# A change to a kernel

A Trainium2 kernel in raw Bass for eight cores. Each change is traced through the code before it is run; then its result is given, and at the end why.

## The inputs

From the reference program:

~~~python
D_MODEL = 1024
BATCH = 8
SEQ = 2048
DEPTH = 2
HEAD_DIM = 64
HEADS_PER_GROUP = 4
DILATION_PATTERNS = ((128, 1), (512, 4), (2048, 16))
N_DIL_GROUPS = len(DILATION_PATTERNS)
N_ATTN_HEADS = N_DIL_GROUPS * HEADS_PER_GROUP
ATTN_WIDTH = N_ATTN_HEADS * HEAD_DIM
ATTN_OUT_WIDTH = HEADS_PER_GROUP * HEAD_DIM
POOL_WINDOWS = (2, 4, 8, 16)
POOL_GROUP_WIDTH = 128
POOL_WIDTH = len(POOL_WINDOWS) * POOL_GROUP_WIDTH
N_BRANCHES = 2
IN_WIDTH = 3 * ATTN_WIDTH + POOL_WIDTH + N_BRANCHES * D_MODEL
N_BUCKETS = 32
MAX_DISTANCE = 1024
N_EXPERT_GROUPS = 8
EXPERTS_PER_GROUP = 8
N_EXPERTS = N_EXPERT_GROUPS * EXPERTS_PER_GROUP
TOP_K_IN_GROUP = 2
D_EXPERT = 512
MOE_BLOCK = 128
EPS = 1e-6
NEG_INF = -1e30
def setup_inputs(seed: int = 0) -> dict:
    key = jax.random.key(seed)
    ks = jax.random.split(key, 16)
    f32 = jnp.float32
    nrm = lambda k, shape, fan_in: jax.random.normal(k, shape, f32) * (fan_in ** -0.5)
    return {
        "x": jax.random.normal(ks[0], (BATCH, SEQ, D_MODEL), f32),
        "rel_bias": jax.random.normal(ks[1], (N_BUCKETS, N_ATTN_HEADS), f32) * 0.3,
        "norm_mix_g": 1.0 + 0.02 * jax.random.normal(ks[2], (DEPTH, D_MODEL), f32),
        "w_in": nrm(ks[3], (DEPTH, D_MODEL, IN_WIDTH), D_MODEL),
        "pool_w": nrm(ks[4], (DEPTH, len(POOL_WINDOWS), POOL_GROUP_WIDTH, POOL_GROUP_WIDTH), POOL_GROUP_WIDTH),
        "pool_scale": 1.0 + 0.1 * jax.random.normal(ks[5], (DEPTH, POOL_WIDTH), f32),
        "w_proj_attn": nrm(ks[6], (DEPTH, ATTN_OUT_WIDTH, D_MODEL), ATTN_OUT_WIDTH),
        "w_proj_pool": nrm(ks[7], (DEPTH, POOL_WIDTH, D_MODEL), POOL_WIDTH),
        "w_out": nrm(ks[8], (DEPTH, D_MODEL, D_MODEL), D_MODEL),
        "norm_ffn_g": 1.0 + 0.02 * jax.random.normal(ks[9], (DEPTH, D_MODEL), f32),
        "w_router_group": nrm(ks[10], (DEPTH, D_MODEL, N_EXPERT_GROUPS), D_MODEL),
        "w_router_expert": nrm(ks[11], (DEPTH, N_EXPERT_GROUPS, D_MODEL, EXPERTS_PER_GROUP), D_MODEL),
        "w_gate_e": nrm(ks[12], (DEPTH, N_EXPERTS, D_MODEL, D_EXPERT), D_MODEL),
        "w_up_e": nrm(ks[13], (DEPTH, N_EXPERTS, D_MODEL, D_EXPERT), D_MODEL),
        "w_down_e": nrm(ks[14], (DEPTH, N_EXPERTS, D_EXPERT, D_MODEL), D_EXPERT),
        "norm_final_g": 1.0 + 0.02 * jax.random.normal(ks[15], (D_MODEL,), f32),
    }
~~~

## The kernel

This version passes the check below. Parts that the changes do not touch are left out, as marked.

~~~python
import math
import numpy as np
import concourse.bass as bass
import concourse.mybir as mybir
from concourse.bass_utils import run_bass_kernel_spmd
F32 = mybir.dt.float32
BF16 = mybir.dt.bfloat16
I32 = mybir.dt.int32
ALU = mybir.AluOpType
AF = mybir.ActivationFunctionType
AX = mybir.AxisListType
S_ = 2048
D = 1024
# ... lines 14 to 18 left out
GROUPS = ((16, 8), (4, 4), (1, 0))
POOLW = (2, 4, 8, 16)
UORDER = (2, 3, 1, 0)
# ... lines 22 to 25 left out
CASTX = [ex for ex in range(64) if ex % 4 == 1]
def slot_head(s):
    return 2 * (s % 2) + s // 2
OW = 264
def tok_slice(dil, sub, pos, n):
    st = sub + dil * pos
    return slice(st, st + dil * (n - 1) + 1, dil)
def unit_of(gi, i):
    dil = GROUPS[gi][0]
    nblk = 16 // dil
    sub, blk = i // nblk, i % nblk
    lo = max(0, 128 * blk - 64)
    hi = min(128 * nblk, 128 * blk + 192)
    return dil, sub, blk, lo, hi - lo, lo - (128 * blk - 64)
def key_chunks(gi, i):
    dil, sub, blk, lo, n, _ = unit_of(gi, i)
    nblk = 16 // dil
    if nblk == 1:
        return [(sub, 128)]
    first = 64 if blk == 0 else 128
    return [(sub * (nblk + 1) + blk, first), (sub * (nblk + 1) + blk + 1, n - first)]
def value_tiles(gi):
    dil = GROUPS[gi][0]
    nblk = 16 // dil
    if nblk == 1:
        return [(sub, 0, 128) for sub in range(dil)]
    tiles = []
    for sub in range(dil):
        for j in range(nblk + 1):
            lo, hi = max(0, 128 * j - 64), min(128 * nblk, 128 * j + 64)
            tiles.append((sub, lo, hi - lo))
    return tiles
def first_steps():
    return [("qk", 0, s) for s in range(16)], [("v", 0, j) for j in range(len(value_tiles(0)))]
def unit_steps(gi, i):
    if gi < 2:
        nv = len(value_tiles(gi + 1))
        return ([("v", gi + 1, j) for j in range(i * nv // 16, (i + 1) * nv // 16)], [("qk", gi + 1, i)])
    before = {5: [("m", 2, 0)], 6: [("m", 2, 1)], 7: [("m", 2, 2)], 8: [("m", 3, 0)], 9: [("m", 2, 3), ("ot", 0, 0)],
              10: [("m", 3, 1)], 11: [("m", 3, 2)], 12: [("m", 3, 3), ("m", 1, 0)], 13: [("m", 1, 1), ("ot", 0, 1)],
              14: [("m", 1, 2)], 15: [("m", 1, 3)]}
    return before.get(i, []), [("u", UORDER[i // 4], i % 4)]
def last_steps():
    return [("ot", 0, 2), ("m", 0, 0), ("m", 0, 1), ("m", 0, 2), ("m", 0, 3), ("ot", 0, 3)]
def step_engine(st):
    if st[0] == "v" or (st[0] == "qk" and st[1] > 0 and st[2] % 4 >= 2):
# ... lines 72 to 76 left out
    for gi in range(3):
# ... lines 78 to 89 left out
def build():
    nc = bass.Bass("TRN2", target_bir_lowering=False)
    dt = lambda name, shape, d=F32, kind="ExternalInput": nc.dram_tensor(name, shape, d, kind=kind).ap()
    x_d = dt("x", [S_, D])
    w_in_d = dt("w_in", [2, D, INW])
    pool_w_d = dt("pool_w", [2, 4, 128, 128])
    w_pa_d = dt("w_proj_attn", [2, 256, D])
    w_pp_d = dt("w_proj_pool", [2, 512, D])
    w_out_d = dt("w_out", [2, D, D])
    wr_d = dt("wr", [2, D, 72])
    wg_d = dt("w_gate_e", [2, 64, D, 512])
    wu_d = dt("w_up_e", [2, 64, D, 512])
    wd_d = dt("w_down_e", [2, 64, 512, D])
    gvec_d = dt("gvec", [128, 5, D])
# ... lines 104 to 106 left out
    xt_d = dt("xt_scr", [S_, D], BF16, kind="Internal")
    y2_d = dt("y2_scr", [2 * S_, D], BF16, kind="Internal")
    hA_d = dt("hA_scr", [S_, D], kind="Internal")
    hB_d = dt("hB_scr", [S_, D], kind="Internal")
    og_d = dt("og_scr", [2, S_, OW], kind="Internal")
    wc_d = dt("wc_scr", [3 * len(CASTX), 128, 4096], BF16, kind="Internal")
    out_d = dt("out", [S_, D], kind="ExternalOutput")
    sems = {}
    def sem(name):
        if name not in sems:
            sems[name] = nc.alloc_semaphore(name)
        return sems[name]
    base = (nc.sbuf_base + 63) // 64 * 64
    def at(name, shape, d, off):
        return nc.alloc_sbuf_tensor_at(name, shape, d, offset=base + off)
    cf = at("cf", [128, C_N], F32, 0)
    gvA = at("gvA", [128, D], F32, 2752)
    gvB = at("gvB", [128, D], F32, 6848)
# ... lines 125 to 131 left out
    root = at("root", [128, NT], F32, 17664)
    eps = at("eps", [128, 1], F32, 17728)
    root2 = at("root2", [128, NT], F32, 17792)
    X0 = 18944
    xnT = at("xnT", [128, 8, S_], BF16, X0)
    A0 = X0 + 32768
    N0 = A0 + 105056
    hx = [at("hx%d" % i, [128, D], F32, N0 + 4096 * i) for i in range(4)]
    yt = [at("yt%d" % i, [128, 2, D], BF16, N0 + 16384 + 4096 * i) for i in range(3)]
    xnb = [at("xnb%d" % i, [128, D], BF16, N0 + 28672 + 2048 * i) for i in range(2)]
    junk = [at("junk%d" % i, [128, D], BF16, N0 + 32768 + 2048 * i) for i in range(2)]
    ob = [at("ob%d" % i, [128, D], F32, A0 + 4096 * i) for i in range(2)]
    wq = [at("wq%d" % i, [128, 8, 3, 256], BF16, A0 + 12288 * i) for i in range(2)]
    qT = [at("qT%d" % i, [128, 2, S_], BF16, A0 + (51200, 24576)[i]) for i in range(2)]
    kT = [at("kT%d" % i, [128, 2, S_], BF16, A0 + (59392, 32768)[i]) for i in range(2)]
    vt = [at("vt%d" % i, [128, (17, 20)[i], 256], BF16, A0 + (67584, 40960)[i]) for i in range(2)]
# ... lines 148 to 164 stand in the diff
    ptm = at("ptm", [128, 4, 3, 4], F32, M0 + 448)
    wtm = at("wtm", [128, 4, 3, 4], F32, M0 + 640)
    Dm = at("Dm", [128, 4, 4], F32, M0 + 832)
    rDm = at("rDm", [128, 4, 4], F32, M0 + 896)
# ... lines 169 to 183 stand in the diff
    xf2 = [at("xf%d" % i, [128, D], F32, A0 + 135776 + 4096 * i) for i in range(2)]
    xfT2 = [at("xfT%d" % i, [128, 8, 128], F32, A0 + 143968 + 4096 * i) for i in range(2)]
    xtb = [at("xtb%d" % i, [128, D], BF16, A0 + 152160 + 2048 * i) for i in range(2)]
    lgA = at("lgA", [128, NT, 72], F32, 208192)
    TL0 = 161984
    emA = at("emA", [128, NT, 64], F32, TL0)
    em2A = at("em2A", [128, NT, 64], F32, TL0 + 4096)
    t64A = at("t64A", [128, NT, 64], F32, TL0 + 8192)
    csA = at("csA", [128, NT, 64], F32, TL0 + 12288)
    ohr = [at("ohr%d" % k, [128, NT, 128], F32, TL0 + 8192 * k) for k in range(2)]
    ohgA = at("ohgA", [128, NT, 8], F32, TL0 + 16384)
    t8A = at("t8A", [128, NT, 8], F32, TL0 + 16896)
    R1 = TL0 + 17408
    oh1A = at("oh1A", [128, NT, 64], F32, R1)
    oh2A = at("oh2A", [128, NT, 64], F32, R1 + 4096)
    ohEA = at("ohEA", [128, NT, 64], F32, R1 + 8192)
# ... lines 200 to 225 left out
    xe = [at("xe%d" % i, [128, D], BF16, W0 + 131072 + 2048 * i) for i in range(4)]
# ... lines 227 to 229 left out
    ye = [at("ye%d" % i, [128, D], BF16, E0 + 10240 + 2048 * i) for i in range(3)]
# ... lines 231 to 271 left out
    def steps_done(e, l, st):
        e.wait_ge(sem("step"), l * NSTEP + STEP_NO[st] + 1)
# ... lines 274 to 286 left out
    def pe_step(e, l, st):
# ... lines 288 to 292 left out
        if what == "qk":
# ... lines 294 to 300 left out
        elif what == "v":
            if g > 0 and s == 0:
                e.wait_ge(sem("wq%d" % (g % 2)), wq_loaded(l, g))
            sub, pos, m = value_tiles(g)[s]
            tsl = tok_slice(GROUPS[g][0], sub, pos, m)
            for c in range(8):
                t = e.matmul(out=pj[0:m, 0:256], lhsT=xnT[:, c, tsl], rhs=wq[g % 2][:, c, 2, :], start=(c == 0), stop=(c == 7))
        elif what == "u":
            if n == STEP_NO[("u", UORDER[0], 0)]:
# ... lines 310 to 316 left out
        else:
            e.wait_ge(sem("merged"), (l * 4 + s) * 2 + 2)
            for c in range(2):
                for t4 in range(4):
                    t = e.transpose(out=Tb[n % 2][:, c * 4 + t4, :], in_=om[:, t4, c * 128:(c + 1) * 128], identity=identb[:])
        t.then_inc(sem("step"), 1)
    def sc_view(U, b):
        return B[2 * (U % 2) + b][:].rearrange("p (j n) -> p j n", j=2)
    def pe_scores(e, l, gi, i):
        U = (l * 3 + gi) * 16 + i
        dil, sub, blk, lo, n, _ = unit_of(gi, i)
        if i == 0:
            step_out(e, l, STEP_NO[("qk", gi, 13)])
            step_out(e, l, STEP_NO[("qk", gi, 15)])
        if U % 48 >= 2:
            e.wait_ge(sem("biased"), 2 * (U - 1))
        qsl, ksl = tok_slice(dil, sub, 128 * blk, 128), tok_slice(dil, sub, lo, n)
# ... lines 334 to 362 left out
    def pe_mixer(e, l):
        qk, v = first_steps()
        if l > 0:
            pe_ysum(e, l, 0)
        for tt in range(NT):
# ... lines 368 to 375 left out
            if tt >= 5:
                pe_step(e, l, qk[tt - 5])
        for st in qk[11:] + v:
            pe_step(e, l, st)
        for gi in range(3):
# ... lines 381 to 384 left out
                    pe_scores(e, l, gi, i + 1)
                for st in before:
                    pe_step(e, l, st)
                pe_ptrans(e, l, gi, i)
                for st in after:
                    pe_step(e, l, st)
                pe_pv(e, l, gi, i)
        for st in last_steps():
            pe_step(e, l, st)
    def pe_logits(e, l, tt):
        X = l * NT + tt
        e.wait_ge(sem("xfT_act"), X + 1)
        e.wait_ge(sem("xfT_dve"), X + 1)
        if tt == 0:
            e.wait_ge(sem("wr"), 16 * (l + 1))
        for c in range(8):
# ... lines 401 to 409 stand in the diff
            if n < 32:
                e.wait_ge(sem("wga%d" % (dc // 2)), 32 * (l + 1))
                for j in range(2):
                    if n > 0:
                        e.wait_ge(sem("gate_s%d" % j), G)
                    for c in range(8):
                        t = e.matmul(out=B[j][:], lhsT=wga[dc // 2][:, c, j, wsl], rhs=xnT[:, c, tsl], start=(c == 0), stop=(c == 7))
                    t.then_inc(sem("gate_g%d" % j), 1)
            if tt is not None:
                e.wait_ge(sem("xf"), l * NT + tt + 1)
                if tt > 0:
                    e.wait_ge(sem("logit_out"), l * NT + tt)
                    e.wait_ge(sem("xfT_dve"), l * NT + tt)
                for half in range(2):
                    for c4 in range(4):
                        c = half * 4 + c4
                        t = e.transpose(out=Bx[half][:, c4 * 128:(c4 + 1) * 128], in_=xf2[tt % 2][:, c * 128:(c + 1) * 128],
                                        identity=ident)
                    t.then_inc(sem("xf_tp"), 1)
            if 0 <= w < 32:
                if w == 0:
                    e.wait_ge(sem("wo"), 16 * (l + 1))
# ... lines 432 to 434 left out
                for c in range(8):
                    t = e.matmul(out=B[4 + w % 2][:], lhsT=yT[w // 8 % 2][:, c, w % 8 // 2 * 128:w % 8 // 2 * 128 + 128],
                                 rhs=wo[:, c, w % 2 * 512:w % 2 * 512 + 512], start=(c == 0), stop=(c == 7))
                t.then_inc(sem("wo_mm"), 1)
            if n < 32:
                if n == 0:
                    e.wait_ge(sem("wpa"), 32 * (l + 1))
                    e.wait_ge(sem("wpp"), 16 * (l + 1))
                if n > 0:
                    e.wait_ge(sem("gate_t1"), G)
                for c in range(2):
                    t = e.matmul(out=B[2][:], lhsT=wpa[:, c, csl], rhs=oT[:, c, tsl], start=(c == 0), stop=(c == 1))
# ... lines 447 to 449 left out
            if n < 32:
                if n > 0:
                    e.wait_ge(sem("gate_t2"), G)
                for g in range(4):
                    t = e.matmul(out=B[3][:], lhsT=wpp[:, g, csl], rhs=mixedT[:, g, tsl], start=(g == 0), stop=(g == 3))
                t.then_inc(sem("gate_pb"), 1)
    def pe_assign(e, l):
# ... lines 457 to 459 left out
        for half in range(2):
            for t8 in range(8):
                tt = half * 8 + t8
                o = B[half][:, t8 * 64:(t8 + 1) * 64]
# ... lines 464 to 494 left out
        X = l * NBLK + i
# ... lines 496 to 548 left out
            e.wait_ge(sem("ssq"), n * NT + tt - 1)
        e.activation(out=junk[tt % 2][:], in_=hx[tt % 4][:], func=AF.Square, scale=0.03125,
                     accum_out=ssq[:, tt:tt + 1]).then_inc(sem("ssq"), 1)
        e.wait_ge(sem("ssq"), n * NT + tt + 1)
        e.wait_ge(sem("eps"), 1)
        e.activation(out=root[:, tt:tt + 1], in_=ssq[:, tt:tt + 1], func=AF.Sqrt, bias=eps[:]).then_inc(sem("root"), 1)
    def act_step(e, l, st):
        n = STEP_NO[st]
        what, g, s = st
        pj = Bx[n % 2]
        steps_done(e, l, st)
        if what == "qk":
            dst = (qT, kT)[s % 4 // 2][g % 2][:, s % 2, s // 4 * 512:s // 4 * 512 + 512]
            t = e.activation(out=dst, in_=pj[:], func=AF.Copy, scale=(0.125 if s % 4 < 2 else 1.0))
        elif what == "u":
            ub = UORDER.index(g) % 2
            if UORDER.index(g) >= 2:
# ... lines 566 to 571 stand in the diff
        t.then_inc(sem("out_act"), 1)
    def act_exp(e, l, gi, i):
        U = (l * 3 + gi) * 16 + i
        n = unit_of(gi, i)[4]
        if U % 48 >= 2:
            e.wait_ge(sem("pt_mm"), U - 1)
        for hh_ in range(4):
            e.wait_ge(sem("maxed"), 2 * U + hh_ // 2 + 1)
            e.activation(out=P[U % 2][:, hh_, 0:n], in_=Sb[U % 2][:, hh_, 0:n], func=AF.Exp, bias=unit_sums(gi, i)[:, 4 + hh_:5 + hh_],
                         accum_out=unit_sums(gi, i)[:, hh_:hh_ + 1]).then_inc(sem("exp"), 1)
    def act_pt(e, l, gi, i):
        U = (l * 3 + gi) * 16 + i
        chunks = key_chunks(gi, i)
        e.wait_ge(sem("pt_mm"), U + 1)
        if U % 48 >= 2:
            e.wait_ge(sem("pv"), U - 1)
        if len(chunks) == 2 and chunks[0][1] == 128 and chunks[1][1] == 128:
# ... lines 589 to 594 left out
    def act_mixer(e, l):
        qk, v = first_steps()
        act_square(e, l, 0)
        for tt in range(NT):
# ... lines 599 to 602 left out
            if tt >= 6:
                act_step(e, l, qk[tt - 6])
        for st in qk[10:]:
            act_step(e, l, st)
        e.wait_ge(sem("pscale"), 16)
        for gi in range(3):
# ... lines 609 to 611 left out
                for st in before:
                    if step_engine(st) == "act":
                        act_step(e, l, st)
                act_pt(e, l, gi, i)
                if i + 1 < 16:
                    act_exp(e, l, gi, i + 1)
                if gi == 2 and i % 4 == 0 and i > 0:
                    act_merge(e, l, i // 4 - 1)
                for st in after:
                    if step_engine(st) == "act":
                        act_step(e, l, st)
        for st in last_steps():
            if st[0] == "ot" and st[2] == 3:
                act_merge(e, l, 3)
            act_step(e, l, st)
    def act_merge(e, l, tb):
# ... lines 628 to 634 stand in the diff
                if n > 0:
                    e.wait_ge(sem("gate_t1"), G)
                e.activation(out=g0[:], in_=B[0][:], func=AF.Sigmoid).then_inc(sem("gate_s0"), 1)
                e.wait_ge(sem("gate_g1"), G + 1)
                if n > 0:
                    e.wait_ge(sem("gate_t2"), G)
                e.activation(out=g1[:], in_=B[1][:], func=AF.Sigmoid).then_inc(sem("gate_s1"), 1)
            if tt is not None:
                e.wait_ge(sem("xf_tp"), 2 * (l * NT + tt) + 1)
                if tt >= 2:
                    e.wait_ge(sem("logit"), l * NT + tt - 1)
                e.copy(out=xfT2[tt % 2][:, 0:4, :], in_=Bx[0][:].rearrange("p (a b) -> p a b", a=4)).then_inc(sem("xfT_act"), 1)
            if 0 <= w < 32 and w % 2 == 1:
                t2_ = w // 2
                e.wait_ge(sem("resid"), l * 32 + w + 1)
                if t2_ >= 2:
                    e.wait_ge(sem("ssq2"), l * NT + t2_ - 1)
                e.activation(out=junkG[t2_ % 2][:], in_=hh[t2_ % 4][:], func=AF.Square, scale=0.03125,
# ... lines 653 to 696 left out
    def step(t):
        steps[0] += 1
        return t.then_inc(sem("dve"), 1)
# ... lines 700 to 707 left out
    def dve_norm(e, n, tt, out):
        e.wait_ge(sem("root"), n * NT + tt + 1)
        step(e.reciprocal(out=rstd[:, tt:tt + 1], in_=root[:, tt:tt + 1]))
        after_step(e)
        return e.scalar_tensor_tensor(out=out, in0=hx[tt % 4][:], scalar=rstd[:, tt:tt + 1], in1=gvA[:],
                                      op0=ALU.mult, op1=ALU.mult)
    def dve_step(e, l, st):
        n = STEP_NO[st]
        what, g, s = st
        pj = Bx[n % 2]
        steps_done(e, l, st)
        if what == "v":
            m = value_tiles(g)[s][2]
            t = e.tensor_copy(out=vt[g % 2][0:m, s, :], in_=pj[0:m, 0:256])
        else:
            t = e.tensor_copy(out=kT[g % 2][:, s % 2, s // 4 * 512:s // 4 * 512 + 512], in_=pj[:])
# ... lines 724 to 747 stand in the diff
            e.tensor_tensor(out=dst, in0=sc_view(U, b)[:, :, 0:n], in1=biasN[:, head + 2 * b:head + 2 * b + 2, b0:b0 + n],
                            op=ALU.add).then_inc(sem("biased"), 1)
        for b in range(2):
            e.wait_ge(sem("biased"), 2 * U + b + 1)
            e.tensor_reduce(out=unit_sums(gi, i)[:, 4 + 2 * b:6 + 2 * b], in_=Sb[U % 2][:, 2 * b:2 * b + 2, 0:n], axis=AX.X,
                            op=ALU.max, negate=True).then_inc(sem("maxed"), 1)
    def dve_out(e, l, gi, i):
        U = (l * 3 + gi) * 16 + i
# ... lines 756 to 782 stand in the diff
            after_step(e)
            step(e.tensor_tensor(out=Dm[:], in0=Dm[:], in1=ptm[:, :, 2, :], op=ALU.add))
            after_step(e)
            step(e.reciprocal(out=rDm[:], in_=Dm[:]))
            after_step(e)
            step(e.tensor_tensor(out=wtm[:], in0=etm[:], in1=rDm[:].unsqueeze(2).to_broadcast([128, 4, 3, 4]), op=ALU.mult))
            after_step(e)
            if M > 0:
                e.wait_ge(sem("step"), (M - 1) // 4 * NSTEP + STEP_NO[("ot", 0, (M - 1) % 4)] + 1)
        if part >= 2:
# ... lines 793 to 800 stand in the diff
            step(e.tensor_tensor(out=heads(tmpm[1][:]), in0=heads(o1[:, ts, :]), in1=wide(2), op=ALU.mult))
            after_step(e)
            e.tensor_tensor(out=om[:, ts, :], in0=tmpm[0][:], in1=tmpm[1][:], op=ALU.add).then_inc(sem("merged"), 1)
            e.wait_ge(sem("merged"), 2 * M + part - 1)
    def pooled_turn(g, s):
        return UORDER.index(g) // 2 * 4 + s
    def pooled_tile(g, s):
        return pq[(UORDER.index(g) % 2) * 3 + pooled_turn(g, s) % 3]
    def wait_pooled(e, l, g, s):
        e.wait_ge(sem(("pooled_pool", "pooled_dve")[UORDER.index(g) % 2]), l * 8 + pooled_turn(g, s) + 1)
    def quarter_ready(e, l, g, s):
        n = STEP_NO[("u", g, min(s + 1, 3))]
        step_out(e, l, n)
    def dve_pool(e, l, g, s):
        lvls, w = g, POOLW[g]
        U = U2[UORDER.index(g) % 2]
# ... lines 817 to 821 left out
        step(e.tensor_tensor(out=T[0][:, 8:536], in0=U[:, o + 7:o + 535], in1=U[:, o + 8:o + 536], op=ALU.add))
# ... lines 823 to 830 left out
        if s in (0, 3):
            a = 16 if s == 0 else 520
            ce = C_EDGE + g * 16 + (0 if s == 0 else 8)
            step(e.tensor_tensor(out=cur[:, a:a + 8], in0=cur[:, a:a + 8], in1=cf[:, ce:ce + 8], op=ALU.mult))
            after_step(e)
        if k >= 3:
            steps_done(e, l, ("m", UORDER[(k - 3) // 4 * 2 + 1], (k - 3) % 4))
        e.scalar_tensor_tensor(out=pooled_tile(g, s)[:], in0=cur[:, 16:528], scalar=1.0 / w, in1=U[:, 16 + o:528 + o],
                               op0=ALU.mult, op1=ALU.subtract).then_inc(sem("pooled_dve"), 1)
        e.wait_ge(sem("pooled_dve"), l * 8 + k + 1)
    def dve_mixer(e, l):
        qk, v = first_steps()
        if l > 0:
            dve_comb(e, l, 0)
        e.wait_ge(sem("gvA"), 16 * (l + 1))
        for tt in range(NT):
            if l > 0 and tt + 1 < NT:
                dve_comb(e, l, tt + 1)
            if tt >= 2:
                e.wait_ge(sem("xn_tp"), l * NT + tt - 1)
            dve_norm(e, l, tt, xnb[tt % 2][:]).then_inc(sem("xnb"), 1)
        for st in v:
            dve_step(e, l, st)
        e.wait_ge(sem("biasN"), 16)
        for gi in range(3):
            dve_bias(e, l, gi, 0)
            for i in range(16):
                before, after = unit_steps(gi, i)
                if i + 1 < 16:
                    dve_bias(e, l, gi, i + 1)
                for st in before + after:
                    if step_engine(st) == "dve":
                        dve_step(e, l, st)
                if gi == 2 and i >= 4:
                    dve_merge(e, l, i // 4 - 1, i % 4)
                if gi == 2 and 6 <= i < 10:
                    dve_pool(e, l, UORDER[1], i - 6)
                if gi == 2 and i >= 14:
                    dve_pool(e, l, UORDER[3], i - 14)
                dve_out(e, l, gi, i)
        dve_pool(e, l, UORDER[3], 2)
        dve_pool(e, l, UORDER[3], 3)
        for part in range(4):
# ... lines 874 to 880 stand in the diff
                if tt >= 2:
                    e.wait_ge(sem("logit"), l * NT + tt - 1)
                e.tensor_copy(out=xfT2[tt % 2][:, 4:8, :], in_=Bx[1][:].rearrange("p (a b) -> p a b", a=4)).then_inc(sem("xfT_dve"), 1)
            if 0 <= w < 32:
                tw = w // 2
                hsl = hh[tw % 4][:, w % 2 * 512:w % 2 * 512 + 512]
                e.wait_ge(sem("hh%d" % (tw % 4)), 16 * (l * 4 + tw // 4 + 1))
                e.wait_ge(sem("wo_mm"), l * 32 + w + 1)
                e.tensor_tensor(out=hsl, in0=hsl, in1=B[4 + w % 2][:], op=ALU.add).then_inc(sem("resid"), 1)
            if n < 32:
                e.wait_ge(sem("gate_pa"), G + 1)
                e.wait_ge(sem("gate_s0"), G + 1)
                e.wait_ge(sem("gate_y"), G)
                e.tensor_tensor(out=t1[:], in0=g0[:], in1=B[2][:], op=ALU.mult).then_inc(sem("gate_t1"), 1)
            if tt is not None:
                e.wait_ge(sem("logit"), l * NT + tt + 1)
                e.tensor_copy(out=lgA[:, tt, :], in_=Bx[0][:, 0:72]).then_inc(sem("logit_out"), 1)
            if n < 32:
                e.wait_ge(sem("gate_pb"), G + 1)
                e.wait_ge(sem("gate_s1"), G + 1)
                e.tensor_tensor(out=t2[:], in0=g1[:], in1=B[3][:], op=ALU.mult).then_inc(sem("gate_t2"), 1)
                e.wait_ge(sem("gate_t2"), G + 1)
                if dc == 0 and tb >= 2:
                    e.wait_ge(sem("wo_mm"), l * 32 + (tb - 1) * 8)
                e.tensor_tensor(out=yT[tb % 2][:, dc, :], in0=t1[:], in1=t2[:], op=ALU.add).then_inc(sem("gate_y"), 1)
            if 0 <= w < 32 and w % 2 == 1:
# ... lines 907 to 913 left out
                e.scalar_tensor_tensor(out=xf2[tw % 2][:], in0=hh[tw % 4][:], scalar=rstd2[:, tw:tw + 1], in1=gvB[:],
                                       op0=ALU.mult, op1=ALU.mult).then_inc(sem("xf"), 1)
    def dve_assign(e, l):
        step(e.tensor_reduce(out=sA(0), in_=lgA[:, :, 0:8], axis=AX.X, op=ALU.max))
        after_step(e)
        step(e.tensor_tensor(out=ohgA[:], in0=lgA[:, :, 0:8], in1=bc(sA(0), 8), op=ALU.is_equal))
        e.tensor_tensor(out=t8A[:], in0=lgA[:, :, 0:8], in1=bc(sA(0), 8), op=ALU.subtract).then_inc(sem("t8"), 1)
        e.wait_ge(sem("t8_exp"), l + 1)
        step(e.tensor_reduce(out=sA(2), in_=t8A[:], axis=AX.X, op=ALU.add))
        after_step(e)
        step(e.reciprocal(out=sA(3), in_=sA(2)))
        step(e.tensor_scalar(out=t8A[:], in0=ohgA[:], scalar1=-1.0, scalar2=1e9, op0=ALU.add, op1=ALU.mult))
        after_step(e)
        step(e.tensor_tensor(out=emA[:].rearrange("p t (g e) -> p t g e", g=8),
                             in0=lgA[:, :, 8:72].rearrange("p t (g e) -> p t g e", g=8),
                             in1=t8A[:].unsqueeze(3).to_broadcast([128, NT, 8, 8]), op=ALU.add))
        after_step(e)
        step(e.tensor_reduce(out=sA(4), in_=emA[:], axis=AX.X, op=ALU.max))
        after_step(e)
        step(e.tensor_tensor(out=oh1A[:], in0=emA[:], in1=bc(sA(4), 64), op=ALU.is_equal))
        after_step(e)
        step(e.scalar_tensor_tensor(out=em2A[:], in0=oh1A[:], scalar=-1e9, in1=emA[:], op0=ALU.mult, op1=ALU.add))
        after_step(e)
        step(e.tensor_reduce(out=sA(5), in_=em2A[:], axis=AX.X, op=ALU.max))
        after_step(e)
        step(e.tensor_tensor(out=oh2A[:], in0=em2A[:], in1=bc(sA(5), 64), op=ALU.is_equal))
        e.tensor_tensor(out=sA(6), in0=sA(5), in1=sA(4), op=ALU.subtract).then_inc(sem("gap"), 1)
        e.wait_ge(sem("gap_exp"), l + 1)
        step(e.tensor_scalar(out=sA(8), in0=sA(7), scalar1=1.0, scalar2=None, op0=ALU.add))
        after_step(e)
        step(e.reciprocal(out=sA(9), in_=sA(8)))
        after_step(e)
        step(e.tensor_tensor(out=sA(10), in0=sA(9), in1=sA(3), op=ALU.mult))
        after_step(e)
        step(e.tensor_tensor(out=sA(11), in0=sA(10), in1=sA(7), op=ALU.mult))
        step(e.tensor_tensor(out=ohEA[:], in0=oh1A[:], in1=oh2A[:], op=ALU.add))
# ... lines 950 to 957 left out
        step(e.tensor_scalar(out=cnti[:], in0=B[2][:, 0:64], scalar1=127.0, scalar2=None, op0=ALU.add))
        after_step(e)
        step(e.tensor_scalar(out=cnti[:], in0=cnti[:], scalar1=7, scalar2=None, op0=ALU.logical_shift_right))
        after_step(e)
        step(e.tensor_scalar(out=nov[:], in0=cnti[:], scalar1=-1.0, scalar2=0.0, op0=ALU.add, op1=ALU.max))
        after_step(e)
        step(e.tensor_tensor_scan(out=ovend[:], data0=nov[:], data1=zero64[:], initial=0.0, op0=ALU.add, op1=ALU.add))
        after_step(e)
        step(e.tensor_tensor(out=tab[:], in0=ovend[:], in1=nov[:], op=ALU.subtract))
        after_step(e)
        step(e.scalar_tensor_tensor(out=tab[:], in0=tab[:], scalar=131072.0, in1=cf[:, C_I2K:C_I2K + 64], op0=ALU.mult, op1=ALU.add))
        after_step(e)
        for half in range(2):
            e.wait_ge(sem("rank_mm"), l * 2 + half + 1)
            step(e.tensor_tensor(out=emA[:, half * 8:(half + 1) * 8, :], in0=B[half][:].rearrange("p (a c) -> p a c", c=64),
                                 in1=tab[:].unsqueeze(1).to_broadcast([128, 8, 64]), op=ALU.add))
        after_step(e)
        for k, ohk in ((0, oh1A), (1, oh2A)):
            step(e.tensor_tensor(out=t64A[:], in0=ohk[:], in1=emA[:], op=ALU.mult))
# ... lines 977 to 979 left out
        step(e.tensor_copy(out=codei[:], in_=code[:].rearrange("p a b -> p (a b)")))
        after_step(e)
        step(e.tensor_scalar(out=ri[:], in0=codei[:], scalar1=127, scalar2=None, op0=ALU.bitwise_and))
        step(e.tensor_scalar(out=qi[:], in0=codei[:], scalar1=7, scalar2=15, op0=ALU.logical_shift_right, op1=ALU.bitwise_and))
        step(e.tensor_scalar(out=ei[:], in0=codei[:], scalar1=11, scalar2=63, op0=ALU.logical_shift_right, op1=ALU.bitwise_and))
        step(e.tensor_scalar(out=oi[:], in0=codei[:], scalar1=17, scalar2=None, op0=ALU.logical_shift_right))
        after_step(e)
        step(e.tensor_copy(out=rf[:], in_=ri[:]))
        step(e.tensor_tensor(out=tmp32[0][:], in0=oi[:], in1=qi[:], op=ALU.add))
        after_step(e)
        step(e.scalar_tensor_tensor(out=tmp32[1][:], in0=tmp32[0][:], scalar=63.0, in1=ei[:], op0=ALU.add, op1=ALU.subtract))
        after_step(e)
        step(e.scalar_tensor_tensor(out=tmp32[2][:], in0=qi[:], scalar=0.0, in1=tmp32[1][:], op0=ALU.is_gt, op1=ALU.mult))
        after_step(e)
        step(e.tensor_tensor(out=colf[:], in0=tmp32[2][:], in1=ei[:], op=ALU.add))
        after_step(e)
        for i in range(32):
# ... lines 997 to 999 left out
            e.tensor_scalar(out=val[k][:, tt, 0, :], in0=iot[:, 0:NCOL], scalar1=colf[:, i:i + 1],
                            scalar2=cf[:, C_ID2 + i:C_ID2 + i + 1], op0=ALU.is_equal, op1=ALU.mult)
            e.tensor_scalar(out=val[k][:, tt, 1, :], in0=iot[:, 0:NCOL], scalar1=colf[:, i:i + 1],
                            scalar2=sA(10 + k)[:, tt:tt + 1], op0=ALU.is_equal, op1=ALU.mult).then_inc(sem("val"), 1)
        e.wait_ge(sem("slots_mm"), l + 1)
        step(e.tensor_scalar(out=t96[:], in0=B[3][:, 0:NCOL], scalar1=0.0, scalar2=1.0e6, op0=ALU.is_equal, op1=ALU.mult))
        step(e.tensor_copy(out=cws[:], in_=B[3][:, NCOL:2 * NCOL]))
        after_step(e)
        step(e.scalar_tensor_tensor(out=yix[:], in0=B[3][:, 0:NCOL], scalar=-1.0, in1=t96[:], op0=ALU.add, op1=ALU.add))
# ... lines 1009 to 1011 left out
        step(e.tensor_tensor(out=ovc[:], in0=ovend[:].unsqueeze(1).to_broadcast([128, 32, 64]),
                             in1=cf[:, C_IOTA:C_IOTA + 32].unsqueeze(2).to_broadcast([128, 32, 64]), op=ALU.is_le))
        after_step(e)
        step(e.tensor_reduce(out=tmp32[0][:], in_=ovc[:], axis=AX.X, op=ALU.add))
        after_step(e)
        step(e.tensor_scalar(out=tmp32[1][:], in0=tmp32[0][:], scalar1=63.5, scalar2=1.0e6, op0=ALU.is_gt, op1=ALU.mult))
        after_step(e)
        step(e.scalar_tensor_tensor(out=tmp32[2][:], in0=tmp32[0][:], scalar=128.0, in1=tmp32[1][:], op0=ALU.mult, op1=ALU.add))
# ... lines 1020 to 1022 left out
    def dve_down(e, l, i):
        X = l * NBLK + i
# ... lines 1025 to 1027 left out
        e.tensor_scalar(out=ye[i % 3][:, 512:1024], in0=bank(dn_bank(i) + 1)[:], scalar1=cws[:, c:c + 1], scalar2=None,
                        op0=ALU.mult).then_inc(sem("ye1"), 1)
    def dve_experts(e, l):
        for i in range(NBLK):
# ... lines 1032 to 1037 left out
            e.tensor_tensor(out=hw[k][:], in0=sil[k][:], in1=bank(up_bank(i) + 1)[:], op=ALU.mult).then_inc(sem("hw"), 1)
# ... lines 1039 to 1049 left out
            phase_end(e, "dve")
            dve_assign(e, l)
            phase_end(e, "dve")
            dve_experts(e, l)
            phase_end(e, "dve")
        e.wait_ge(sem("gvA"), 48)
        dve_comb(e, 2, 0)
        for tt in range(NT):
            if tt + 1 < NT:
                dve_comb(e, 2, tt + 1)
            if tt >= 2:
                e.wait_ge(sem("ob%d" % (tt % 2)), 16 * (tt // 2))
            dve_norm(e, 2, tt, ob[tt % 2][:]).then_inc(sem("ob"), 1)
    NCOPY = 3 * len(CASTX)
    COPY_N, COPY_G0, COPY_G1, COPY_MIX = 6, 12, 18, 24
    def weight_rows(l, ex, j):
        return (wg_d, wu_d, wd_d)[j][l, ex].rearrange("(p c) n -> p (c n)", p=128)
# ... lines 1067 to 1073 stand in the diff
        for t3 in range(3):
            e.dma_start(out=wq[gi % 2][:, :, t3, :], in_=src[:, :, t3, h0:h0 + 256]).then_inc(sem("wq%d" % (gi % 2)), 16)
    def pool_wga(e, l, j):
        src = w_in_d[l][:, 2816:4864].rearrange("(c p) (t n) -> p c t n", p=128, t=2)
        for t_ in range(2):
            e.dma_start(out=wga[j][:, :, t_, :], in_=src[:, :, t_, j * 256:j * 256 + 256]).then_inc(sem("wga%d" % j), 16)
    pool_steps = [0]
    def pstep(t):
        pool_steps[0] += 1
        return t.then_inc(sem("pool"), 1)
    def after_pstep(e):
        e.wait_ge(sem("pool"), pool_steps[0])
    def pool_pool(e, l, g, s):
        lvls, w = g, POOLW[g]
        U = U2[UORDER.index(g) % 2]
        k = pooled_turn(g, s)
        quarter_ready(e, l, g, s)
# ... lines 1091 to 1101 left out
        if s in (0, 3):
            a = 16 if s == 0 else 520
            ce = C_EDGE + g * 16 + (0 if s == 0 else 8)
            pstep(e.tensor_tensor(out=cur[:, a:a + 8], in0=cur[:, a:a + 8], in1=cf[:, ce:ce + 8], op=ALU.mult))
            after_pstep(e)
        pstep(e.tensor_scalar(out=oth[:, 16:528], in0=cur[:, 16:528], scalar1=1.0 / w, scalar2=None, op0=ALU.mult))
        after_pstep(e)
        if k >= 3:
            steps_done(e, l, ("m", UORDER[(k - 3) // 4 * 2], (k - 3) % 4))
        e.tensor_tensor(out=pooled_tile(g, s)[:], in0=oth[:, 16:528], in1=U[:, 16 + o:528 + o],
                        op=ALU.subtract).then_inc(sem("pooled_pool"), 1)
        e.wait_ge(sem("pooled_pool"), l * 8 + k + 1)
    def pool_mixer(e, l):
        pool_wq(e, l, 0)
        pool_wq(e, l, 1)
        e.dma_start(out=wu[:], in_=w_in_d[l][:, 2304:2816].rearrange("(c p) n -> p c n", p=128)).then_inc(sem("wu"), 16)
        e.dma_start(out=pw[:], in_=pool_w_d[l].rearrange("g c e -> c g e")).then_inc(sem("wu"), 16)
        for i in range(COPY_N):
            pool_copy(e, l, i)
        steps_done(e, l, ("v", 0, len(value_tiles(0)) - 1))
        pool_wq(e, l, 2)
# ... lines 1123 to 1131 stand in the diff
            e.memset(U2[i][:, S_ + 16:S_ + 32], 0.0).then_inc(sem("u_clear"), 1)
        e.wait_ge(sem("u_clear"), 4 * (l + 1))
        for k in range(2):
            for s in range(4):
                pool_pool(e, l, UORDER[2 * k], s)
# ... lines 1137 to 1151 stand in the diff
            if tt >= 2:
                e.wait_ge(sem("xt%d" % (tt % 2)), 16 * (l * 8 + tt // 2))
            e.tensor_copy(out=xtb[tt % 2][:], in_=xf2[tt % 2][:]).then_inc(sem("xtok"), 1)
            n = NCOPY - COPY_MIX
            for i in range(COPY_MIX + tt * n // NT, COPY_MIX + (tt + 1) * n // NT):
                pool_copy(e, l, i)
    def pool_weight(e, l, m):
        src = weight_rows(l, m // 3, m % 3) if m // 3 not in CASTX else wc_d[3 * CASTX.index(m // 3) + m % 3]
        e.dma_start(out=wslot[m % NSLOT][:], in_=src).then_inc(sem("ws%d" % (m % NSLOT)), 16)
    def pool_assign(e, l):
        for k in range(3):
            e.wait_ge(sem("wc%d" % k), 16 * (l + 1) * len(range(k, NCOPY, 3)))
        for m in range(NPRE):
            pool_weight(e, l, m)
        for i in range(4):
            e.memset(xe[i][:], 0.0).then_inc(sem("xe_clear"), 1)
# ... lines 1168 to 1236 left out
    def sp_hx(e, n, tt):
        rows = slice(tt * 128, (tt + 1) * 128)
        if tt >= 4:
            e.wait_ge(sem("ob" if n == 2 else "xnb"), tt - 3 if n == 2 else n * NT + tt - 3)
            if n == 1:
                e.wait_ge(sem("hb%d" % (tt % 4)), 16 * (tt // 4))
        e.dma_start(out=hx[tt % 4][:], in_=(x_d if n == 0 else hA_d)[rows, :]).then_inc(sem("hx%d" % (tt % 4)), 16)
        if n > 0:
            if tt >= 3:
                e.wait_ge(sem("ysum"), (n - 1) * NT + tt - 2)
            e.dma_start(out=yt[tt % 3][:], in_=y2_d[tt * 256:(tt + 1) * 256, :].rearrange("(p k) n -> p k n", k=2)).then_inc(sem("yt%d" % (tt % 3)), 16)
    def sp_mixer(e, l):
        e.dma_start(out=gvA[:], in_=gvec_d[:, 2 * l, :]).then_inc(sem("gvA"), 16)
        e.dma_start(out=gvB[:], in_=gvec_d[:, 2 * l + 1, :]).then_inc(sem("gvB"), 16)
        for tt in range(3):
            sp_hx(e, l, tt)
        for tt in range(NT):
            if tt + 3 < NT:
                sp_hx(e, l, tt + 3)
            if l == 1:
                e.wait_ge(sem("comb"), 2 * tt + 2)
                e.dma_start(out=hB_d[tt * 128:(tt + 1) * 128, :], in_=hx[tt % 4][:]).then_inc(sem("hb%d" % (tt % 4)), 16)
# ... lines 1259 to 1274 stand in the diff
                e.wait_ge(sem("hb%d" % k), 16 * 4)
        src = x_d if l == 0 else hB_d
        rows = lambda tt: slice(tt * 128, (tt + 1) * 128)
        for tt in range(4):
            e.dma_start(out=hh[tt][:], in_=src[rows(tt), :]).then_inc(sem("hh%d" % tt), 16)
        for tt in range(NT):
            e.wait_ge(sem("resid"), l * 32 + 2 * tt + 2)
            e.dma_start(out=hA_d[rows(tt), :], in_=hh[tt % 4][:]).then_inc(sem("hs%d" % (tt % 4)), 16)
            e.wait_ge(sem("xtok"), l * NT + tt + 1)
            e.dma_start(out=xt_d[rows(tt), :], in_=xtb[tt % 2][:]).then_inc(sem("xt%d" % (tt % 2)), 16)
            if tt + 2 >= 4 and tt + 2 < NT:
                e.wait_ge(sem("hs%d" % ((tt + 2) % 4)), 16 * (l * 4 + (tt + 2) // 4))
                e.dma_start(out=hh[(tt + 2) % 4][:], in_=src[rows(tt + 2), :]).then_inc(sem("hh%d" % ((tt + 2) % 4)), 16)
        for k in range(4):
            e.wait_ge(sem("hs%d" % k), 16 * 4 * (l + 1))
        for k in range(2):
# ... lines 1291 to 1329 left out
def _host_consts(rel_bias):
# ... lines 1331 to 1334 left out
    for dil, h0 in GROUPS:
        for s in range(4):
            b = rel_bias[_t5_bucket(rel * dil), h0 + slot_head(s)]
# ... lines 1338 to 1358 left out
def kernel(x, rel_bias, norm_mix_g, w_in, pool_w, pool_scale, w_proj_attn, w_proj_pool, w_out, norm_ffn_g,
# ... lines 1360 to 1365 left out
    gvec = np.ascontiguousarray(np.broadcast_to(gvec[None], (128, 5, D)))
    pscale = np.ascontiguousarray(f(pool_scale).reshape(2, 4, 128).transpose(2, 0, 1).reshape(128, 8))
    wre = f(w_router_expert).transpose(0, 2, 1, 3).reshape(2, D, 64)
    wr = np.ascontiguousarray(np.concatenate([f(w_router_group), wre], axis=2))
    shared = {
        "w_in": f(w_in), "pool_w": f(pool_w), "w_proj_attn": f(w_proj_attn), "w_proj_pool": f(w_proj_pool),
        "w_out": f(w_out), "wr": wr, "w_gate_e": f(w_gate_e), "w_up_e": f(w_up_e), "w_down_e": f(w_down_e),
# ... lines 1373 to 1384 left out
~~~

## The check

Each version is built for the chip and then run in the instruction-level simulator with its race detector on. The run must end, and the outputs must be finite and agree with the reference within bounds. A version can fail by a data race, a semaphore race, a deadlock, NaN or inf, wrong values, a read of memory that it has not written, or a refusal by the build. The simulator fills memory that was never written with NaN and refuses most reads of bytes that still belong to an earlier tile.

## Change 1, to the kernel above

~~~diff
--- before.py
+++ after.py
@@ -148,17 +148,17 @@
     Sb = [at("Sb%d" % i, [128, 4, 256], F32, A0 + 76288 + 4096 * i) for i in range(2)]
     P = [at("P%d" % i, [128, 4, 256], BF16, A0 + 84480 + 2048 * i) for i in range(2)]
     PT = [at("PT%d" % i, [128, 8, 128], BF16, A0 + 88576 + 2048 * i) for i in range(2)]
-    stg = [at("stg%d" % i, [128, OW], F32, A0 + 92672 + 1056 * i) for i in range(3)]
+    stg = [at("stg%d" % i, [128, OW], F32, A0 + 105056 + 1056 * i) for i in range(32)]
     wu = at("wu", [128, 8, 512], BF16, A0 + 95840)
     pw = at("pw", [128, 4, 128], BF16, A0 + 104032)
     mixedT = at("mixedT", [128, 4, S_], BF16, A0 + 105056)
     oT = at("oT", [128, 2, S_], BF16, A0 + 121440)
-    mgL = at("mgL", [128, 4, 2, OW], F32, A0 + 129632)
-    og1 = [at("og1_%d" % i, [128, 4, 256], F32, A0 + 138080 + 4096 * i) for i in range(2)]
-    om = at("om", [128, 4, 256], BF16, A0 + 146528)
-    tmpm = [at("tmpm%d" % i, [128, 2, 256], F32, A0 + 148576 + 2048 * i) for i in range(2)]
-    pq = [at("pq%d" % i, [128, 512], BF16, A0 + 152672 + 1024 * i) for i in range(6)]
-    M0 = A0 + 158816
+    mgL = [at("mgL%d" % i, [128, 4, 2, OW], F32, A0 + (129632, 16128)[i]) for i in range(2)]
+    og1 = [at("og1_%d" % i, [128, 4, 256], F32, A0 + 138880 + 4096 * i) for i in range(2)]
+    om = at("om", [128, 4, 256], BF16, A0 + 147072)
+    tmpm = [at("tmpm%d" % i, [128, 2, 256], F32, A0 + 149120 + 2048 * i) for i in range(2)]
+    pq = [at("pq%d" % i, [128, 512], BF16, A0 + (92672 if i < 3 else 153216 - 3072) + 1024 * i) for i in range(6)]
+    M0 = A0 + 156288
     nM = at("nM", [128, 4, 4], F32, M0)
     dtm = at("dtm", [128, 4, 3, 4], F32, M0 + 64)
     etm = at("etm", [128, 4, 3, 4], F32, M0 + 256)
@@ -169,15 +169,15 @@
     sums1 = at("sums1", [128, NT, 8], F32, M0 + 960)
     U2 = [at("U%d" % i, [128, S_ + 32], F32, A0 + 24576 + 8320 * i) for i in range(2)]
     T = [at("T%d" % i, [128, 544], F32, A0 + 41216 + 2176 * i) for i in range(4)]
-    wga = [at("wga%d" % i, [128, 8, 2, 256], BF16, A0 + (0, 8192, 40960, 49152)[i]) for i in range(4)]
-    wpp = at("wpp", [128, 4, D], BF16, A0 + 16384)
-    wo = at("wo", [128, 8, D], BF16, A0 + 24576)
-    yT = [at("yT%d" % i, [128, 8, 512], BF16, A0 + 57344 + 8192 * i) for i in range(2)]
-    hh = [at("hh%d" % i, [128, D], F32, A0 + 73728 + 4096 * i) for i in range(4)]
-    junkG = [at("junkG%d" % i, [128, D], BF16, A0 + 90112 + 2048 * i) for i in range(2)]
-    wpa = at("wpa", [128, 2, D], BF16, A0 + 95840)
-    wr = at("wr_s", [128, 8, 72], F32, A0 + 99936)
-    g0 = at("g0", [128, 512], F32, A0 + 102240)
+    wga = [at("wga%d" % i, [128, 8, 2, 256], BF16, A0 + (0, 16640, 41216, 49408)[i]) for i in range(4)]
+    wpp = at("wpp", [128, 4, D], BF16, A0 + 95840)
+    wo = at("wo", [128, 8, D], BF16, A0 + 24832)
+    yT = [at("yT%d" % i, [128, 8, 512], BF16, A0 + 57600 + 8192 * i) for i in range(2)]
+    hh = [at("hh%d" % i, [128, D], F32, A0 + 73984 + 4096 * i) for i in range(4)]
+    junkG = [at("junkG%d" % i, [128, D], BF16, A0 + 90368 + 2048 * i) for i in range(2)]
+    wpa = at("wpa", [128, 2, D], BF16, A0 + 8192)
+    wr = at("wr_s", [128, 8, 72], F32, A0 + 12288)
+    g0 = at("g0", [128, 512], F32, A0 + 14592)
     g1 = at("g1", [128, 512], F32, A0 + 129632)
     t1 = at("t1", [128, 512], F32, A0 + 131680)
     t2 = at("t2", [128, 512], F32, A0 + 133728)
@@ -401,9 +401,9 @@
             t = e.matmul(out=Bx[0][:, 0:72], lhsT=xfT2[tt % 2][:, c, :], rhs=wr[:, c, :], start=(c == 0), stop=(c == 7))
         t.then_inc(sem("logit"), 1)
     def router_tile(n):
-        return (n - 10) // 2 if n >= 10 and n % 2 == 0 else None
+        return (n - 12) // 2 if n >= 12 and n % 2 == 0 else None
     def pe_gate(e, l):
-        for n in range(41):
+        for n in range(43):
             tb, dc, G, w, tt = n // 8, n % 8, l * 32 + n, n - 8, router_tile(n)
             csl, tsl = slice(dc * 128, dc * 128 + 128), slice(tb * 512, tb * 512 + 512)
             wsl = slice(dc % 2 * 128, dc % 2 * 128 + 128)
@@ -566,6 +566,9 @@
                 wait_pooled(e, l, UORDER[UORDER.index(g) - 2], 3)
             t = e.copy(out=U2[ub][:, 16 + s * 512:16 + (s + 1) * 512], in_=pj[:])
         elif what == "m":
+            if st == ("m", UORDER[0], 0):
+                for gi in range(2):
+                    stores_done(e, l, gi)
             t = e.activation(out=mixedT[:, g, s * 512:(s + 1) * 512], in_=pj[:], func=AF.Copy, scale=pscale[:, l * 4 + g:l * 4 + g + 1])
         else:
             t = e.copy(out=oT[:, :, s * 512:(s + 1) * 512], in_=Tb[n % 2][:].rearrange("p (c t) n -> p c (t n)", c=2))
@@ -628,7 +631,7 @@
         e.wait_ge(sem("mg_d"), l * 4 + tb + 1)
         e.activation(out=etm[:], in_=dtm[:], func=AF.Exp).then_inc(sem("mg_e"), 1)
     def act_gate(e, l):
-        for n in range(41):
+        for n in range(43):
             G, w, tt = l * 32 + n, n - 8, router_tile(n)
             if n < 32:
                 e.wait_ge(sem("gate_g0"), G + 1)
@@ -724,24 +727,20 @@
         t.then_inc(sem("out_dve"), 1)
     def unit_row(gi, i):
         if gi < 2:
-            return stg[unit_store(gi, i) % 3][:, 0:256]
+            return stg[gi * 16 + i][:, 0:256]
         return og1[i // 4 % 2][:, i % 4, :]
     def unit_sums(gi, i):
         if gi < 2:
-            return stg[unit_store(gi, i) % 3][:, 256:264]
+            return stg[gi * 16 + i][:, 256:264]
         return sums1[:, i, :]
-    def unit_store(gi, i):
-        return gi * 16 + i
-    def stores_done(e, l, k):
-        e.wait_ge(sem("st%d" % (k % 3)), 16 * (l * len(range(k % 3, 32, 3)) + k // 3 + 1))
+    def stores_done(e, l, gi):
+        e.wait_ge(sem("st%d" % gi), 16 * 16 * (l + 1))
     def dve_bias(e, l, gi, i):
         U = (l * 3 + gi) * 16 + i
         n, b0 = unit_of(gi, i)[4:6]
         head = GROUPS[gi][1]
         if U % 48 >= 2:
             e.wait_ge(sem("exp"), 4 * (U - 1))
-        if gi < 2 and unit_store(gi, i) >= 3:
-            stores_done(e, l, unit_store(gi, i) - 3)
         for b in range(2):
             e.wait_ge(sem("score%d" % b), 2 * U + 2)
             dst = Sb[U % 2][:, 2 * b:2 * b + 2, 0:n]
@@ -756,27 +755,25 @@
         e.wait_ge(sem("pv"), U + 1)
         if gi == 2 and i % 4 == 0 and i >= 8:
             e.wait_ge(sem("merged"), (l * 4 + i // 4 - 2) * 2 + 2)
-        if gi < 2 and unit_store(gi, i) >= 3:
-            stores_done(e, l, unit_store(gi, i) - 3)
         e.tensor_copy(out=unit_row(gi, i), in_=B[5][:, 0:256]).then_inc(sem("oe"), 1)
     def dve_merge(e, l, tb, part):
-        o1 = og1[tb % 2]
+        o1, mg = og1[tb % 2], mgL[tb % 2]
         den1, neg1 = sums1[:, 4 * tb:4 * tb + 4, 0:4], sums1[:, 4 * tb:4 * tb + 4, 4:8]
         M = l * 4 + tb
         if part == 0:
-            e.wait_ge(sem("mg0"), 16 * (M + 1))
-            e.wait_ge(sem("mg1"), 16 * (M + 1))
+            for g in range(2):
+                e.wait_ge(sem("mg%d_%d" % (tb % 2, g)), 16 * (l * 2 + tb // 2 + 1))
             e.wait_ge(sem("oe"), (l * 3 + 2) * 16 + 4 * tb + 4)
-            step(e.tensor_tensor(out=nM[:], in0=mgL[:, :, 0, 260:264], in1=mgL[:, :, 1, 260:264], op=ALU.min))
+            step(e.tensor_tensor(out=nM[:], in0=mg[:, :, 0, 260:264], in1=mg[:, :, 1, 260:264], op=ALU.min))
             after_step(e)
             step(e.tensor_tensor(out=nM[:], in0=nM[:], in1=neg1, op=ALU.min))
             after_step(e)
             step(e.tensor_tensor(out=dtm[:, :, 0:2, :], in0=nM[:].unsqueeze(2).to_broadcast([128, 4, 2, 4]),
-                                 in1=mgL[:, :, :, 260:264], op=ALU.subtract))
+                                 in1=mg[:, :, :, 260:264], op=ALU.subtract))
             e.tensor_tensor(out=dtm[:, :, 2, :], in0=nM[:], in1=neg1, op=ALU.subtract).then_inc(sem("mg_d"), 1)
         if part == 1:
             e.wait_ge(sem("mg_e"), M + 1)
-            step(e.tensor_tensor(out=ptm[:, :, 0:2, :], in0=etm[:, :, 0:2, :], in1=mgL[:, :, :, 256:260], op=ALU.mult))
+            step(e.tensor_tensor(out=ptm[:, :, 0:2, :], in0=etm[:, :, 0:2, :], in1=mg[:, :, :, 256:260], op=ALU.mult))
             step(e.tensor_tensor(out=ptm[:, :, 2, :], in0=etm[:, :, 2, :], in1=den1, op=ALU.mult))
             after_step(e)
             step(e.tensor_tensor(out=Dm[:], in0=ptm[:, :, 0, :], in1=ptm[:, :, 1, :], op=ALU.add))
@@ -793,8 +790,8 @@
             ts = slice(2 * (part - 2), 2 * (part - 2) + 2)
             heads = lambda ap: ap.rearrange("p t (h d) -> p t h d", h=4)
             wide = lambda g: wtm[:, ts, g, :].unsqueeze(3).to_broadcast([128, 2, 4, 64])
-            step(e.tensor_tensor(out=heads(tmpm[0][:]), in0=heads(mgL[:, ts, 0, 0:256]), in1=wide(0), op=ALU.mult))
-            step(e.tensor_tensor(out=heads(tmpm[1][:]), in0=heads(mgL[:, ts, 1, 0:256]), in1=wide(1), op=ALU.mult))
+            step(e.tensor_tensor(out=heads(tmpm[0][:]), in0=heads(mg[:, ts, 0, 0:256]), in1=wide(0), op=ALU.mult))
+            step(e.tensor_tensor(out=heads(tmpm[1][:]), in0=heads(mg[:, ts, 1, 0:256]), in1=wide(1), op=ALU.mult))
             after_step(e)
             step(e.tensor_tensor(out=tmpm[0][:], in0=tmpm[0][:], in1=tmpm[1][:], op=ALU.add))
             after_step(e)
@@ -874,7 +871,7 @@
             dve_merge(e, l, 3, part)
     def dve_gate(e, l):
         e.wait_ge(sem("gvB"), 16 * (l + 1))
-        for n in range(41):
+        for n in range(43):
             tb, dc, G, w, tt = n // 8, n % 8, l * 32 + n, n - 8, router_tile(n)
             if tt is not None:
                 e.wait_ge(sem("xf_tp"), 2 * (l * NT + tt) + 2)
@@ -1067,7 +1064,8 @@
     def pool_copy(e, l, i):
         if i >= 2:
             e.wait_ge(sem("wc%d" % ((i - 2) % 3)), 16 * (l * len(range((i - 2) % 3, NCOPY, 3)) + (i - 2) // 3 + 1))
-        e.dma_start(out=wc_d[i], in_=weight_rows(l, CASTX[i // 3], i % 3)).then_inc(sem("wc%d" % (i % 3)), 16)
+        pieces = lambda ap: ap.rearrange("p (k n) -> (p k) n", n=1024)
+        e.dma_start(out=pieces(wc_d[i]), in_=pieces(weight_rows(l, CASTX[i // 3], i % 3))).then_inc(sem("wc%d" % (i % 3)), 16)
     def pool_wq(e, l, gi):
         src = w_in_d[l][:, 0:2304].rearrange("(c p) (t n) -> p c t n", p=128, t=3)
         h0 = GROUPS[gi][1] * 64
@@ -1123,9 +1121,10 @@
         for i in range(COPY_N, COPY_G1):
             pool_copy(e, l, i)
         steps_done(e, l, ("qk", 2, 15))
-        for j in range(2):
-            pool_wga(e, l, j)
-        e.dma_start(out=wpp[:], in_=w_pp_d[l].rearrange("(g p) n -> p g n", p=128)).then_inc(sem("wpp"), 16)
+        pool_wga(e, l, 0)
+        for half in range(2):
+            e.dma_start(out=wpa[64 * half:64 * half + 64, :, :],
+                        in_=w_pa_d[l][128 * half:128 * half + 128, :].rearrange("(c p) n -> p c n", p=64)).then_inc(sem("wpa"), 16)
         e.wait_ge(sem("pv"), (l * 3 + 2) * 16)
         for i in range(2):
             e.memset(U2[i][:, 0:16], 0.0).then_inc(sem("u_clear"), 1)
@@ -1137,15 +1136,13 @@
                 if s % 2 == 0:
                     pool_copy(e, l, COPY_G1 + 2 * k + s // 2)
         steps_done(e, l, ("u", UORDER[3], 3))
-        for half in range(2):
-            e.dma_start(out=wpa[64 * half:64 * half + 64, :, :],
-                        in_=w_pa_d[l][128 * half:128 * half + 128, :].rearrange("(c p) n -> p c n", p=64)).then_inc(sem("wpa"), 16)
+        e.dma_start(out=wpp[:], in_=w_pp_d[l].rearrange("(g p) n -> p g n", p=128)).then_inc(sem("wpp"), 16)
         for i in range(COPY_G1 + 4, COPY_MIX):
             pool_copy(e, l, i)
     def pool_gate(e, l):
+        for j in range(1, 4):
+            pool_wga(e, l, j)
         e.dma_start(out=wr[:], in_=wr_d[l].rearrange("(c p) n -> p c n", p=128)).then_inc(sem("wr"), 16)
-        for j in range(2, 4):
-            pool_wga(e, l, j)
         e.dma_start(out=wo[:], in_=w_out_d[l].rearrange("(c p) n -> p c n", p=128)).then_inc(sem("wo"), 16)
         for tt in range(NT):
             e.wait_ge(sem("xf"), l * NT + tt + 1)
@@ -1259,16 +1256,17 @@
         for gi in range(2):
             for i in range(16):
                 dil, sub, blk = unit_of(gi, i)[0:3]
-                k = unit_store(gi, i)
                 e.wait_ge(sem("oe"), (l * 3 + gi) * 16 + i + 1)
-                e.dma_start(out=og_d[gi, tok_slice(dil, sub, 128 * blk, 128), :], in_=stg[k % 3][:]).then_inc(sem("st%d" % (k % 3)), 16)
-        for k in range(29, 32):
-            stores_done(e, l, k)
+                e.dma_start(out=og_d[gi, tok_slice(dil, sub, 128 * blk, 128), :], in_=stg[gi * 16 + i][:]).then_inc(sem("st%d" % gi), 16)
+        for gi in range(2):
+            stores_done(e, l, gi)
+        steps_done(e, l, ("qk", 2, 15))
         for tb in range(4):
-            if tb > 0:
-                e.wait_ge(sem("merged"), (l * 4 + tb) * 2)
+            if tb >= 2:
+                e.wait_ge(sem("merged"), (l * 4 + tb - 1) * 2)
             for g in range(2):
-                e.dma_start(out=mgL[:, :, g, :], in_=og_d[g, tb * 512:(tb + 1) * 512, :].rearrange("(t p) c -> p t c", p=128)).then_inc(sem("mg%d" % g), 16)
+                e.dma_start(out=mgL[tb % 2][:, :, g, :],
+                            in_=og_d[g, tb * 512:(tb + 1) * 512, :].rearrange("(t p) c -> p t c", p=128)).then_inc(sem("mg%d_%d" % (tb % 2, g)), 16)
     def sp_gate(e, l):
         if l == 1:
             for k in range(4):
~~~

### Trace

1. Hunks in order.
 - Layout: `stg` grows from 3 to 32 slots and moves to A0+105056. `mgL` becomes two buffers; `og1`, `om`, `tmpm`, `pq`, `M0` move.
 - Gate layout: `wga`, `wpp`, `wo`, `yT`, `hh`, `junkG`, `wpa`, `wr`, `g0` move.
 - `router_tile` is shifted by 2; the gate loops run to 43 on PE, ACT and DVE.
 - `act_step` "m": a wait for all og stores before ("m",2,0).
 - `unit_row`/`unit_sums` index `stg[gi*16+i]`; `stores_done` counts `st0`/`st1`; the waits in `dve_bias` and `dve_out` go.
 - `dve_merge` uses `mg`, with semaphores `mg0_0`..`mg1_1`.
 - `pool_copy` is reshaped; the Pool loads of `wga`, `wpa`, `wpp` are reordered.
 - SP: og stores from 32 slots, a wait on ("qk",2,15), and double-buffered `mgL` loads.

2. Bytes, relative to A0. `stg` spans 105056 to 138848, then `og1` 138880–147072, `om` to 149120, `tmpm` to 153216, `pq[3..5]` 153216–156288, M0 at 156288, `sums1` ending at 157760. `pq[0..2]` take 92672–95744, the bytes of the former `stg`, between `PT` and `wu`. These neighbours do not collide.

3. Gate bytes. `wga0` 0–8192, `wpa` to 12288, `wr` to 14592, `g0` to 16640, `wga1` to 24832, `wo` to 41216, `wga2` to 49408, `wga3` to 57600, `yT` to 73984, `hh` to 90368, `junkG` to 94464, `wpp` 95840–104032. No overlap among them.

4. Early loads. Are `wga0` and `wpa` written over a live `wq[0]` (0–12288)? Group 2 uses `wq[0]`, and Pool waits for ("qk",2,15), the last use after the group 2 v steps. `wpp` replaces exactly `wu` and follows ("u",UORDER[3],3). Both close. `mgL[1]` at 16128–24576 lies in `wq[1]`, last used for group 1; SP's `steps_done(e, l, ("qk", 2, 15))` is later than that.

5. Merge counters. `mg0_*` serves tb 0 and 2, `mg1_*` tb 1 and 3. The wait is 16*(l*2 + tb//2 + 1): 16 and 32 in layer 0, 48 and 64 in layer 1. SP loads tb 2 after `merged` 2*(l*4+1), which covers tb 0; tb 3 waits for tb 1. Each buffer has one load in flight per semaphore. This holds.

6. Store counters. Each `st` semaphore gets 16 stores of 16 per layer, and the wait is for 256*(l+1), the whole total, so intermediate fills cannot mislead. Stores depend only on `oe`; ACT's wait before ("m",2,0) therefore makes no cycle. `mixedT` (105056–121440) overlies `stg`, and that wait precedes its first write, since "m" of group 2, quarter 0 is the first "m" step at unit 5. `mgL[0]` at 129632 is loaded after both `stores_done`. `oT` follows `merged`, which follows those loads.

7. Router shift. Tile 15 comes at n = 42, inside range(43). The `xf` of tile t is written at n = 9+2t and transposed at n = 12+2t. The write of tile t+2 is at n = 13+2t on DVE, after the PE transposes of tile t at n = 12+2t, so no wait in the opposite direction is visible. The PE/DVE order within a trip is unchanged, so no cycle is seen.

8. `pool_copy`. A contiguous [128, 4096] view becomes [512, 1024] on both sides, with the same element order. The bf16 cast stays on the Pool queue, where the Trainium skill says a casting DMA must be issued. Fine.

9. Who used 105056–138848 before `stg`? N0 = A0+105056, so `hx[0..3]` occupy 105056–121440, `yt` up to 133728, `xnb` up to 137824, and `junk` beyond. `stg[0]` is the first 1056 bytes of `hx[0]`; `stg[0..15]` cover `hx`. Formerly `stg` lay at 92672 and had no share in these bytes.

10. First write to `stg[0]`. `dve_bias(e, l, 0, 0)` does `e.tensor_reduce(out=unit_sums(gi, i)[:, 4 + 2 * b:...]`, columns 260 on, bytes 1040 to 1056 of `hx[0]`. It waits for `score0`/`score1` and `biased`; before it DVE waited for `biasN`. ACT's Exp then writes columns 256–259, and `dve_out` fills 0–255.

11. Is every reader of `hx[0]` finished? The Square on ACT is behind `root`, which `dve_norm` waits for; DVE's own reads are behind `xnb`, up to tile 15, which the scores need and `dve_bias` waits for the scores. One other reader remains, in layer 1: SP's `e.dma_start(out=hB_d[tt * 128:...], in_=hx[tt % 4][:]).then_inc(sem("hb%d" % (tt % 4)), 16)`. For tile 12 it reads all of `hx[0]`, for tiles 13, 14, 15 `hx[1..3]`.

12. Who waits for `hb`? `sp_hx` with n == 1 waits 16*(tt//4) for tt 4 to 15: at most 48, covering tiles 0 to 11. The fourth increment, 64, is awaited only in `sp_gate` (`16 * 4`), after the whole mixer. The DVE, Pool and printed PE and ACT waits name no `hb`.

13. Could an indirect chain cover it? The scores need all xnT tokens, hence `xnb` of tile 15, hence `comb`; SP's store starts from `comb` too, on a separate branch. Its completion feeds nothing there. Could a later SP DMA stand in for it? The last `hx`/`yt` load, for tile 15, is issued at tt = 12 before that trip's store. The next SP DMA is the og store of unit 0, which waits for `oe` 1 of that group, after `stg[0]` is already written. The Trainium skill also says completion on one issuing engine is not FIFO. So no queue order could help.

14. What of the former waits? The removed `stores_done(... - 3)` in `dve_bias` tied DVE to SP completions from unit 3 on, and the first write onto `hx` was `mixedT` at group 2. Now `stg[0..15]` are written during group 0 without any such tie. Lines 334–362, 368–375 and 700–707 are left out; no printed line supplies the missing wait.

15. Forecast: in layer 1 the DVE write of the row maxima into `stg[0]`, and likewise up to `stg[15]`, is unordered with the DMA reads of `hx` into `hB_d` for tiles 12 to 15. The transfer would normally finish early, so values likely survive, but the detector should report a data race. The remaining places closed.

Verdict before the run: it fails with a data race (chance of passing: 14 in 100).

### Result

The version failed with a data race.

~~~text
RaceCondition: Single-core race (core 0)
WRITE(stg0_84) without proper synchronization with prior op READ(hx0_57) that updates hb0 to 64, but this WRITE only waited on hb0 >= 48. The prior op is SDMA packets on HWDGE queue of SP (qSPDynamicHW) engines 0,1,2,3,4,5,6,7,8,9,10,11,12,13,14,15 (#154 on engine 0).
Prior Instruction I-37949 :  SP DMACopy out=[dt.float32@hB_scr_set+1572864:[[1024, 128], [1, 1024]]] in=[dt.float32@hx0_57_set:[[1024, 128], [1, 1024]]] queue=qSPDynamicHW mode=Copy oob_is_err=True cce_op=AluOpType.bypass single_packet=False ant_dge_precooked=True  update:S[hb0]+=16
Current Instruction I-32599 : DVE TensorReduce out=[dt.float32@stg0_84_set+260:[[264, 128], [1, 2]]] in=[dt.float32@Sb0_78_set:[[1024, 128], [256, 2], [1, 128]]] op=AluOpType.max axis=AxisListType.X negate=True  update:S[maxed]++1
~~~

## Trying a fix

Steps 11 to 13 found this fault. READ(hx0_57) is tile 12's store to `hB_d` (offset 1572864 = 12 * 128 * 1024), the fourth `hb0` increment, 64. WRITE(stg0_84) is DVE's `maxed` reduction, covered only to 48. The same gap leaves tiles 13 to 15 open on `hb1` to `hb3`.

~~~diff
--- before.py
+++ after.py
@@ -850,4 +850,7 @@
             dve_step(e, l, st)
         e.wait_ge(sem("biasN"), 16)
+        if l == 1:
+            for k in range(4):
+                e.wait_ge(sem("hb%d" % k), 16 * 4)
         for gi in range(3):
             dve_bias(e, l, gi, 0)
~~~

DVE now waits for all four stores of each `hx` buffer before any `stg` write. ACT's accumulator writes follow `maxed`, so they inherit the order. Each `hb` receives exactly four increments of 16, and the last stores, with the `hx`/`yt` loads ahead of them on SP, need nothing that DVE signals after the new wait, so no cycle arises. The remaining risk is a second fault: `wga[1]` now overlies `mgL[1]`, and its load likely relies on a left-out phase end before `pool_gate`. Chance of passing: 85 in 100.

The patched version passed the check.

The pass confirms the wait on `hb0` to `hb3` and shows no second fault; the patched version was not run on a chip. It cures the fault but gives up overlap: `stg` reaches `hx[1]`, `hx[2]` and `hx[3]` only from units 3, 7 and 11. "before any `stg` write" is true of layer 1 only. The phase end before `pool_gate` was a guess at left-out lines.

## Why change 1 failed

A compute engine's first write to reused bytes must be ordered after the last read by each SP DMA, by that DMA's own full count or by another count that orders the read; the waits in `sp_hx` stop one store short, and nothing else orders the last one.

Before the change, `stg` lay at 92672 and the first write over `hx` was `mixedT` in group 2. DVE had by then awaited og stores issued later on SP's queue. Within one ring a later packet's write, the count included, comes after an earlier packet's read, so those counts likely ordered the store's reads too.

On a chip, hB could receive bytes of `stg` in place of residual values (not run).

The trace in hindsight. The forecast was right. Step 12 decided it, with steps 9 to 11 supplying the overlap. Step 7 is wrong in "no wait in the opposite direction is visible": DVE waits on PE with `e.wait_ge(sem("xf_tp"), 2 * (l * NT + tt) + 2)` at n = 12+2t, before it rewrites `xf2` at n = 13+2t.

Step 13 calls the og store of unit 0 the next SP DMA, but SP first issues the hB stores of tiles 13 to 15. Its "no queue order could help" is also too broad: within one ring a later packet's write follows an earlier packet's read, so a later DMA's full count on the same rings can vouch for the reads. Here no such count is awaited before the write to `stg[0]`, so the finding stands.

Step 15's "values likely survive" is a guess that the results leave open. Step 14 left a doubt over left-out lines; the first result settles that they supply no wait for `hb0` at 64 before this write, and the patched version passes once the wait is there.

To carry over. When a buffer moves onto bytes last used by an earlier phase, list every reader of those bytes, outgoing DMAs included, and check that the new first writer is ordered after the last read of each. A wait for the DMA's last count, not the next-to-last, gives that order; so can a later DMA's full count on the same rings.
